# A change to a kernel

A Trainium2 kernel in Tile. Each change is traced through the code before it is run; then its result is given, and at the end why.

## The inputs

From the reference program:

~~~python
D_MODEL = 1024
BATCH = 1
SEQ = 512
DEPTH = 2
GRID_W = 64
CTX_LEN = 256
N_MIXERS = 2
N_FNET_LAYERS = (DEPTH + 1) // 2
N_RWKV_LAYERS = DEPTH // 2
N_VRES_LAYERS = N_RWKV_LAYERS - 1
FNET_GROUPS = 4
FNET_GROUP_DIM = D_MODEL // FNET_GROUPS
HEAD_SIZE = 64
N_HEADS = D_MODEL // HEAD_SIZE
D_DECAY_LORA = 64
D_AAA_LORA = 64
D_MV_LORA = 32
D_GATE_LORA = 128
N_DIRS = 2
N_EXPERTS = 16
D_EXPERT = 1024
CAPACITY_FACTOR = 2
NORM_EPS = 1e-6
LNX_EPS = 64e-5
CHUNK = 128
D_MIX = D_MODEL
GMLP_HEADS = 4
GMLP_HEAD_DIM = 64
GMLP_W = GMLP_HEADS * GMLP_HEAD_DIM
SSD_HEADS = 6
SSD_HEAD_DIM = 64
SSD_W = SSD_HEADS * SSD_HEAD_DIM
SSD_GROUPS = 2
SSD_STATE = 64
SSD_CONV = 4
SSD_XBC = SSD_W + 2 * SSD_GROUPS * SSD_STATE
MLA_HEADS = 6
MLA_NOPE = 64
MLA_ROPE = 32
MLA_V = 64
MLA_W = MLA_HEADS * MLA_V
MLA_Q_RANK = 384
MLA_KV_RANK = 256
ROPE_BASE = 10000.0
D_FF = 4 * D_MODEL
EPS = 1e-6
IN_WIDTHS = (2 * GMLP_W, SSD_W, SSD_XBC, SSD_HEADS, MLA_Q_RANK, MLA_KV_RANK, MLA_ROPE)
def setup_inputs(seed=0):
    out = dict(first_inputs(seed))
    for name, value in second_inputs(seed + 1).items():
        if name != "x":
            out[name + "_2"] = value
    return out
def setup_inputs(seed=0):
    import zlib
    import numpy as np
    out = dict(_drawn_inputs(seed))
    spreads = {}
    factors = {'ada_b': 3.055,
     'fnet_bo': 8.0,
     'rw_w1': 3.51,
     'rw_w2': 3.481,
     'rw_lnx_b': 8.0,
     'gmlp_v_norm_g_2': 8.0,
     'gmlp_b_s_2': 8.0,
     'ssd_conv_b_2': 2.832,
     'ssd_norm_g_2': 4.084,
     'mla_q_norm_g_2': 8.0,
     'mla_kv_norm_g_2': 8.0,
     'final_norm_g_2': 2.816}
    for name, (base, spread) in spreads.items():
        noise = np.random.default_rng([zlib.crc32(name.encode()), seed]).standard_normal(out[name].shape)
        drawn = base * np.exp(spread * noise) if base else spread * noise
        out[name] = __import__('jax').numpy.asarray(drawn.astype(out[name].dtype))
    for name, factor in factors.items():
        out[name] = (out[name] * factor).astype(out[name].dtype)
    return out
~~~

## The kernel

This version passes the check below. Parts that the changes do not touch are left out, as marked.

~~~python
import math
from contextlib import ExitStack, contextmanager
import numpy as np
import concourse.bass as bass
import concourse.tile as tile
from concourse import mybir
from concourse._compat import with_exitstack
F32 = mybir.dt.float32
F32R = mybir.dt.float32r
AF = mybir.ActivationFunctionType
ALU = mybir.AluOpType
AX = mybir.AxisListType
P = 128
D = 1024
KD = 8
T = 512
TC = 256
def _hilo(a):
    a = np.asarray(a, np.float64)
    u = a.astype(np.float32).view(np.uint32)
    hi = ((u + np.uint32(0x7FF) + ((u >> np.uint32(12)) & np.uint32(1))) & np.uint32(0xFFFFF000)).view(np.float32)
    lo = (a - hi.astype(np.float64)).astype(np.float32)
    ul = lo.view(np.uint32)
    lo = ((ul + np.uint32(0x7FF) + ((ul >> np.uint32(12)) & np.uint32(1))) & np.uint32(0xFFFFF000)).view(np.float32)
    return np.stack([hi, lo])
def _dft(n, scale, sin_sign=1.0):
    i = np.arange(n, dtype=np.float64)
    ang = 2.0 * np.pi * (np.outer(i, i) % n) / n
    return np.cos(ang) * scale, sin_sign * np.sin(ang) * scale
# ... lines 30 to 39 stand in the diff
    iotac = np.broadcast_to((np.arange(64)[None, :] - 32 * ((np.arange(4) // 2) % 2)[:, None]).reshape(1, 256), (P, 256))
    cx = (p % 64)[:, None]
    cc = (p % 32)[:, None]
    le = (p[:, None] <= p[None, :]).astype(np.float64)
    mbs = (le - 1.0) * 1e30
    out["k_misc"] = np.concatenate([ident, iota64, iotac, cx, cc, le, mbs, mbs.T], axis=1).astype(np.float32)
    t = np.arange(64)
    st = p[:, None] % 64
    masks = [st < t, st <= t, st >= t, st > t]
    reset = np.broadcast_to((np.arange(768) % 64 != 0)[None], (P, 768))
    blk = (p[:, None] // 64 == p[None] // 64)
    heads = (p[:, None] // 64 == np.arange(64)[None])
    out["k_rw"] = np.concatenate([reset] + masks + [blk, heads], axis=1).astype(np.float32)
    half = 16
    inv_freq = np.power(np.float32(10000.0), -np.arange(half, dtype=np.float32) / np.float32(half)).astype(np.float32)
    ang = (np.arange(T, dtype=np.float32)[None, :] * inv_freq[:, None]).astype(np.float32)
    c, s = np.cos(ang), np.sin(ang)
    out["k_rope"] = np.concatenate([np.tile(np.concatenate([c, c]), (4, 1)), np.tile(np.concatenate([-s, s]), (4, 1))], axis=1)
# ... lines 58 to 63 stand in the diff
    def __init__(self, ctx, tc, I):
        self.ctx, self.tc, self.nc, self.I = ctx, tc, tc.nc, I
        self.cp = ctx.enter_context(tc.tile_pool(name="cp", bufs=1))
        self.n = 0
        self.dq = 0
    def nm(self, s):
        self.n += 1
        return f"{s}_{self.n}"
    @contextmanager
    def slab(self, n, kb=2, wr=WR, ws=WS):
        with self.tc.tile_pool(name=self.nm("wp"), bufs=1) as wp, self.tc.tile_pool(name=self.nm("sl"), bufs=n) as sl, \
                self.tc.tile_pool(name=self.nm("ps"), bufs=8, space=bass.MemoryType.PSUM) as ps:
            self.wp, self.sl, self.NU, self.ps, self.wr, self.ws = wp, sl, n, ps, wr, ws
            yield
    def small(self, shape):
        return self.sl.tile(list(shape), F32, name=self.nm("s"), tag="s", bufs=12)
    def u(self, shape=(P, T), dt=F32, name="u"):
        return self.sl.tile(list(shape), dt, name=self.nm(name), tag="u", bufs=self.NU)
    def ur(self, shape=(P, T)):
        return self.u(shape, F32R, "r")
    def bank(self, tag="ps", bufs=8):
        return self.ps.tile([P, 512], F32, name=self.nm("b" + tag), tag=tag, bufs=bufs)
    def wraw(self, ap, k, n):
        t = self.wp.tile([P, k, n], F32, name=self.nm("wr"), tag="wr", bufs=self.wr)
        self.nc.sync.dma_start(t, ap)
        return t
    def wpair(self, shape):
        return [self.wp.tile(shape, F32R, name=self.nm(tag), tag=tag, bufs=self.ws) for tag in ("wh", "wl")]
    def wsplit(self, raw, pool=False):
        nc = self.nc
        hi, lo = self.wpair(list(raw.shape))
        nc.scalar.activation(hi, raw, AF.Copy)
        (nc.gpsimd if pool else nc.vector).tensor_sub(lo, raw, hi.bitcast(F32))
        return hi, lo
    def split(self, hi, lo, src, scale=None):
        nc = self.nc
        if scale is None:
            nc.scalar.activation(hi, src, AF.Copy)
            nc.vector.tensor_sub(lo, src, hi.bitcast(F32))
        else:
            nc.scalar.activation(hi, src, AF.Copy, scale=scale)
            nc.vector.scalar_tensor_tensor(lo, src, scale, hi.bitcast(F32), op0=ALU.mult, op1=ALU.subtract)
    def dense(self, W, n0, n1, moves, evac, K=D):
        kk = K // P
        Wv = W.rearrange("(k p) n -> p k n", p=P)
        for c0 in range(n0, n1, 256):
            c1 = min(c0 + 256, n1)
            js = list(range(0, c1 - c0, P))
            qs = [[self.bank() for _ in moves] for _ in js]
            for k0 in range(0, kk, 4):
                k1 = min(k0 + 4, kk)
                hi, lo = self.wsplit(self.wraw(Wv[:, k0:k1, c0:c1], k1 - k0, c1 - c0))
                for jj, j0 in enumerate(js):
                    j1 = min(j0 + P, c1 - c0)
                    for i, (xs, t) in enumerate(moves):
                        self.mm3(qs[jj][i][:j1 - j0, :t], [(hi[:, k - k0, j0:j1], lo[:, k - k0, j0:j1], xs[k][0], xs[k][1]) for k in range(k0, k1)],
                                 start=k0 == 0, stop=k1 == kk)
            for jj, j0 in enumerate(js):
                m = min(P, c1 - c0 - j0)
                for i, (xs, t) in enumerate(moves):
                    evac(i, (c0 + j0 - n0) // P, qs[jj][i][:m, :t], m)
    def mm3(self, q, parts, start=True, stop=True):
        nc = self.nc
        n = len(parts)
        for k, (wh, wl, xh, xl) in enumerate(parts):
            nc.tensor.matmul(q, wh, xh, start=start and k == 0, stop=False)
            nc.tensor.matmul(q, wh, xl, start=False, stop=False)
            nc.tensor.matmul(q, wl, xh, start=False, stop=stop and k == n - 1)
    def setup(self):
        nc, I, cp = self.nc, self.I, self.cp
        m = cp.tile([P, 450 + 3 * P], F32, name="misc")
# ... lines 135 to 138 left out
        self.ones = cp.tile([P, P], F32, name="ones")
        nc.vector.memset(self.ones, 1.0)
        self.router = []
        for i in range(2):
            r = cp.tile([P, KD, 16], F32, name=f"router{i}")
            nc.sync.dma_start(r, I["moe_router"][i].rearrange("(k p) e -> p k e", p=P))
            self.router.append(r)
        self.sel = cp.tile([16, 2, P], F32, name="sel")
        nc.sync.dma_start(self.sel, I["k_sel"].rearrange("e (j p) -> e j p", p=P))
        self.eps = cp.tile([P, 1], F32, name="eps")
        nc.vector.memset(self.eps, 1e-6)
        self.eps12 = cp.tile([P, 1], F32, name="eps12")
        nc.vector.memset(self.eps12, 1e-12)
        groups = [
            [("c", 8), ("c_ctx", 8), ("norm_g", 32), ("fnet_bo", 8), ("final_g", 8)],
            [("ada_b", 96), ("norm_mix_g_2", 16), ("norm_mlp_g_2", 16)],
            [("final_norm_g_2", 8), ("ssd_norm_g_2", 6), ("gmlp_v_norm_g_2", 4), ("mla_q_norm_g_2", 6),
             ("mla_kv_norm_g_2", 4), ("ssd_conv_w_2", 40), ("ssd_conv_b_2", 10)],
            [("rw_mix", 48), ("rw_w0", 16), ("rw_a0", 16), ("rw_kk", 8), ("rw_ka", 8), ("rw_rk", 8), ("rw_lnx_w", 8), ("rw_lnx_b", 8)],
        ]
        self.V = {}
        for gi, g in enumerate(groups):
            g = [e for e in g if e[0] in I]
            rows = sum(r for _, r in g)
            raw = self.u([P, P])
            o = 0
            for name, r in g:
                a = I[name]
                fl = a if len(a.shape) == 1 else a.rearrange({2: "a b -> (a b)", 3: "a b c -> (a b c)"}[len(a.shape)])
                nc.sync.dma_start(raw[o:o + r], fl.rearrange("(r p) -> r p", p=P))
                o += r
            q = self.bank()
            nc.tensor.transpose(q[:, :rows], raw[:rows], self.ident[:rows, :rows])
            col = cp.tile([P, rows], F32, name=f"vcol{gi}")
            nc.vector.tensor_copy(col, q[:, :rows])
            o = 0
            for name, r in g:
                self.V[name] = col[:, o:o + r]
                o += r
    def transpose_in(self, src, t, dst):
        nc = self.nc
        for a in range(t // P):
            for b in range(2):
                r = self.u()
                nc.sync.dma_start(r, src[a * P:(a + 1) * P, b * 512:(b + 1) * 512])
                q = self.bank()
                for k in range(4):
                    nc.tensor.transpose(q[:, k * P:(k + 1) * P], r[:, k * P:(k + 1) * P], self.ident)
                nc.scalar.activation(dst[:, 4 * b:4 * b + 4, a * P:(a + 1) * P], q.rearrange("p (k t) -> p k t", k=4), AF.Copy)
    def ada_prep(self):
        nc = self.nc
        cc = self.cp.tile([P, KD, 4], F32R, name="c4")
        s = self.u([P, KD, 2])
        nc.scalar.activation(s[:, :, 0], self.V["c"], AF.Silu)
        nc.scalar.activation(s[:, :, 1], self.V["c_ctx"], AF.Silu)
# ... lines 194 to 196 left out
        self.ada = [[None] * 6 for _ in range(2)]
    def ada_cols(self, layer, js):
        nc = self.nc
        Wv = self.I["ada_w"][layer].rearrange("(k p) n -> p k n", p=P)
        for j in js:
            row = [self.u([4, 512]) for _ in range(2)]
            for h in range(2):
                q = self.bank()
                for kp in range(4):
                    c0 = j * D + h * 512
                    hi, lo = self.wsplit(self.wraw(Wv[:, 2 * kp:2 * kp + 2, c0:c0 + 512], 2, 512))
                    for k2 in range(2):
                        k = 2 * kp + k2
                        nc.tensor.matmul(q[:4], self.c4[:, k], hi[:, k2], start=k == 0, stop=False)
                        nc.tensor.matmul(q[:4], self.c4[:, k], lo[:, k2], start=False, stop=k == KD - 1)
                nc.scalar.activation(row[h], q[:4], AF.Copy)
            q = self.bank()
            for k in range(KD):
                nc.tensor.transpose(q[:, 4 * k:4 * k + 4], row[k // 4][:, k % 4 * P:(k % 4 + 1) * P], self.ident[:4, :4])
            a4 = self.u([P, KD, 4])
            nc.vector.tensor_copy(a4, q[:, :32].rearrange("p (k c) -> p k c", c=4))
            r = self.cp.tile([P, KD, 2], F32, name=self.nm("ada"))
            nc.vector.tensor_add(r, a4[:, :, 0:2], a4[:, :, 2:4])
            b = self.V["ada_b"][:, layer * 48 + j * 8:layer * 48 + j * 8 + 8]
            nc.vector.tensor_add(r, r, b[:, :, None].to_broadcast([P, KD, 2]))
            self.ada[layer][j] = r
    def mod_vec(self, layer, which, s):
        nc = self.nc
        sc = self.ada[layer][3 * which + 1][:, :, s]
        sh = self.ada[layer][3 * which][:, :, s]
        g = self.V["norm_g"][:, (layer * 2 + which) * 8:(layer * 2 + which) * 8 + 8]
        A = self.cp.tile([P, KD], F32, name=self.nm("modA"))
        nc.vector.tensor_scalar_add(A, sc, 1.0)
        nc.vector.tensor_mul(A, A, g)
        B = self.cp.tile([P, KD], F32, name=self.nm("modB"))
        nc.vector.tensor_copy(B, sh)
        return A, B
    def rs(self, q, dim, t=T):
        nc = self.nc
        r = self.u()[:, :t]
        nc.scalar.activation(r, q, AF.Ln, bias=self.eps, scale=1.0 / dim)
        nc.scalar.activation(r, r, AF.Exp, scale=-0.5)
        return r
    def rsqrt(self, x, pool):
        nc = self.nc
        I32 = mybir.dt.int32
        y, w = [pool.tile(list(x.shape), F32, name=self.nm("nr"), tag="nr", bufs=4) for _ in range(2)]
        nc.vector.tensor_scalar(y.bitcast(I32), x.bitcast(I32), 1, None, op0=ALU.logical_shift_right)
        nc.vector.tensor_scalar(y.bitcast(I32), y.bitcast(I32), -1, 0x5F3759DF, op0=ALU.mult, op1=ALU.add)
        for i in range(4):
            nc.vector.tensor_mul(w, y, y)
            nc.vector.tensor_mul(w, w, x)
            nc.vector.tensor_scalar(w, w, -0.5, 1.5, op0=ALU.mult, op1=ALU.add)
            nc.vector.tensor_mul(x if i == 3 else y, y, w)
    def rstd(self, x, t):
        nc = self.nc
        q = self.bank()
        for k in range(KD):
            s = self.u()
            nc.scalar.activation(s[:, :t], x[:, k], AF.Square)
            nc.tensor.matmul(q[:, :t], self.ones, s[:, :t], start=k == 0, stop=k == KD - 1)
        return self.rs(q[:, :t], D, t)
    def modulate(self, x, t, A, B):
        nc = self.nc
        r = self.rstd(x, t)
        for k in range(KD):
            h = self.u()[:, :t]
            nc.vector.tensor_mul(h, x[:, k], r)
            nc.scalar.activation(h, h, AF.Identity, bias=B[:, k:k + 1], scale=A[:, k:k + 1])
# ... lines 266 to 319 stand in the diff
        cap = 2 * t // 16
        A, B = self.mod_vec(layer, 1, s)
        R = self.router[layer]
        hx = [[[self.ur() for _ in range(2)] for _ in range(nt)] for _ in range(2)]
        ql = self.bank()
        qt = None
        for k, h in self.modulate(x, t, A, B):
            nc.tensor.matmul(ql[:16, :t], R[:, k], h, start=k == 0, stop=k == KD - 1)
            if k % 4 == 0:
                qt = [self.bank() for _ in range(nt)]
            for a in range(nt):
                nc.tensor.transpose(qt[a][:, k % 4 * P:(k % 4 + 1) * P], h[:, a * P:(a + 1) * P], self.ident)
            if k % 4 == 3:
                for a in range(nt):
                    self.split(hx[0][a][k // 4], hx[1][a][k // 4], qt[a])
        lT = self.u([16, T])[:, :t]
        nc.scalar.activation(lT, ql[:16, :t], AF.Copy)
        lg = self.bank()
        for a in range(nt):
            nc.tensor.transpose(lg[:, 16 * a:16 * a + 16], lT[:, a * P:(a + 1) * P], self.ident[:16, :16])
        lv = lg[:, :16 * nt].rearrange("p (a e) -> p a e", e=16)
        st = self.small([P, 2, nt])
        mx, sm = st[:, 0], st[:, 1]
        nc.vector.tensor_reduce(mx, lv, axis=AX.X, op=ALU.max)
        aff = self.small([P, nt, 16])
        nc.vector.tensor_sub(aff, lv, mx[:, :, None].to_broadcast([P, nt, 16]))
        nc.scalar.activation(aff, aff, AF.Exp)
        nc.vector.tensor_reduce(sm, aff, axis=AX.X, op=ALU.add)
        nc.vector.reciprocal(sm, sm)
        nc.vector.tensor_mul(aff, aff, sm[:, :, None].to_broadcast([P, nt, 16]))
        q = self.bank()
        for a in range(nt):
# ... lines 352 to 354 left out
        for r in range(cap // 8):
            m8 = self.small([16, 8])
            nc.vector.max(m8, cur)
            nxt = self.u([16, T])[:, :t]
            nc.vector.match_replace(nxt, m8, cur, -1.0)
            cur = nxt
        mask = self.u([16, T])[:, :t]
        nc.vector.tensor_scalar(mask, cur, 0.0, None, op0=ALU.is_lt)
        slot, one = self.u([16, t]), self.u([16, t])
        nc.gpsimd.memset(one, 1.0)
        nc.vector.tensor_tensor_scan(slot, one, mask, 0.0, op0=ALU.mult, op1=ALU.add)
        nc.vector.tensor_mul(slot, slot, mask)
        nc.vector.tensor_scalar_add(slot, slot, -1.0)
        q = self.bank()
        for a in range(nt):
            nc.tensor.transpose(q[:, 16 * a:16 * a + 16], slot[:, a * P:(a + 1) * P], self.ident[:16, :16])
# ... lines 371 to 381 stand in the diff
        wg, wu, wd = I["moe_wg"][layer], I["moe_wu"][layer], I["moe_wd"][layer]
        M = P if two else 64
        XS, GT, YX, YC, HT = {}, {}, {}, {}, {}
        self.nsplit = 0
        def onehot(g):
            out = []
            for src, io in ((X, self.iota64[:, None, :].to_broadcast([P, 4, 64])),) + \
                    (((C, self.iotac.rearrange("p (e c) -> p e c", e=4)),) if two else ()):
                o = []
                sv = src["slotT"][:, :, 4 * g:4 * g + 4]
                for a in range(0, src["nt"], 2):
                    tl = self.ur([P, 2, 4, 64])
                    for i in range(2):
                        nc.vector.tensor_tensor(tl[:, i], sv[:, a + i, :, None].to_broadcast([P, 4, 64]), io, op=ALU.is_equal)
                        o.append(tl[:, i])
                out.append(o)
# ... lines 398 to 400 left out
        def gather(g, k, oh):
            q = self.bank()
            ks = slice(k % 4 * P, (k % 4 + 1) * P)
            for src, ohm, off in zip((X, C), oh, (0, 256)):
                m = 2 * src["nt"]
                i = 0
                for a in range(src["nt"]):
                    for hl in range(2):
                        nc.tensor.matmul(q[:, off:off + 256], src["hx"][hl][a][k // 4][:, ks], ohm[a].rearrange("p e c -> p (e c)"),
                                         start=i == 0, stop=i == m - 1, skip_group_check=True)
                        i += 1
            qx = q[:, :256].rearrange("p (e c) -> p e c", e=4)
            if not two:
                sh = self.ur([P, 4, 2, 64])
                self.split(sh[:, :, 0], sh[:, :, 1], qx)
                XS[g, k] = sh
                return
            sh, sl = self.pair([P, 4, M])
            qc = q[:, 256:].rearrange("p (e c) -> p e c", e=4)
            for par in range(2):
                for qq, o0 in ((qx, 64 * par), (qc, 64 - 64 * par)):
                    self.split(sh[:, par::2, o0:o0 + 64], sl[:, par::2, o0:o0 + 64], qq[:, par::2])
            XS[g, k] = (sh, sl)
        def gates(g, oh):
            q = self.bank()
            for el in range(4):
                e = 4 * g + el
                for src, ohm, r0 in zip((X, C), oh, (xcol(e), 64 - xcol(e))):
                    for a in range(src["nt"]):
                        nc.tensor.matmul(q[r0:r0 + 64, el:el + 1], ohm[a][:, el].bitcast(F32), src["aff"][:, a, e:e + 1],
                                         start=a == 0, stop=a == src["nt"] - 1, skip_group_check=True)
            gt = self.small([P, 4])
# ... lines 433 to 437 left out
        def work(n):
            for _ in range(min(n, len(jobs))):
                jobs.pop(0)()
        def proj(W, e, hs, ls, after=None):
            qs = [self.bank() for _ in range(2)]
            Wv = W[e].rearrange("(k p) n -> p k n", p=P)
            for k in range(KD):
                raw = self.wraw(Wv[:, k:k + 1], 1, D)
                self.nsplit += 1
                wh, wl = self.wsplit(raw, pool=self.nsplit % self.PSPLIT == 0)
                ops = [(a, wh) for a in hs(k)] + [(a, wl) for a in ls(k)]
                for i, (a, w) in enumerate(ops):
                    for h in range(2):
                        nc.tensor.matmul(qs[h][:a.shape[1]], a, w[:, 0, h * 512:(h + 1) * 512], start=k == 0 and i == 0,
                                         stop=k == KD - 1 and i == len(ops) - 1, skip_group_check=True)
                if after is not None:
                    after(k)
                work(self.JOBS)
            return qs
        def fold(q, r0=0):
            s = self.u()
            o = 64 - r0
            nc.scalar.activation(s[r0:r0 + 64], q[o:o + 64], AF.Copy)
            nc.vector.tensor_add(s[r0:r0 + 64], s[r0:r0 + 64], q[r0:r0 + 64])
            return s
        def ops_of(tl, el):
            if two:
                return [tl[0][:, el], tl[1][:, el]], [tl[0][:, el]]
            return [tl[:, el].rearrange("p a c -> p (a c)")], [tl[:, el, 0]]
        def gate(e):
            g, el = divmod(e, 4)
            qg = proj(wg, e, lambda k: ops_of(XS[g, k], el)[0], lambda k: ops_of(XS[g, k], el)[1])
            hid = [self.u() if two else fold(q) for q in qg]
# ... lines 471 to 473 left out
        def up(e, hid):
# ... lines 475 to 482 left out
            for h in range(2):
                nc.vector.tensor_mul(hid[h][:M], hid[h][:M], qu[h][:M] if two else fold(qu[h])[:M])
            def turn(h):
# ... lines 486 to 489 left out
                if two:
                    HT[e].append(self.pair([P, 4, M]))
# ... lines 492 to 515 left out
        def scatter(src, s, Y, e0, cvec):
# ... lines 517 to 524 left out
            def one(k):
                yh, yl = Y[k // 4]
                ks = slice(k % 4 * P, (k % 4 + 1) * P)
# ... lines 528 to 532 left out
        def add(e):
# ... lines 534 to 551 left out
    def rwkv_project(self, x, c, sc):
        nc, I, V = self.nc, self.I, self.V
# ... lines 554 to 557 left out
        for s, (src, t, o) in enumerate(((c, TC, 0), (x, T, TC))):
            A, B = self.mod_vec(1, 0, 1 - s)
# ... lines 560 to 591 left out
                nc.vector.scalar_tensor_tensor(m, xx[k][:, o:], V["rw_mix"][:, 8 * j + k:8 * j + k + 1], hs[k][:, o:], op0=ALU.mult, op1=ALU.add)
# ... lines 593 to 598 left out
        only = ((TC, T),)
        def lora1(X, raw, parts, func):
            hi, lo = self.wsplit(raw)
            out = u3(F32R), u3(F32R)
            for (o, t), (xs, _) in zip(parts, moves(X, parts)):
                q = self.bank()
                self.mm3(q[:, :t], [(hi[:, k], lo[:, k], xs[k][0], xs[k][1]) for k in range(KD)])
                src = q[:, :t]
                if func is not None:
                    f = self.u([P, T])[:, :t]
                    nc.scalar.activation(f, q[:, :t], func)
                    src = f
                self.split(out[0][:, o:o + t], out[1][:, o:o + t], src)
            return out
        def lora2(W, hid, base, dst):
            raw = self.wraw(W.rearrange("d j n -> (d j) n")[:, None, :], 1, D)
            hi, lo = self.wsplit(raw)
# ... lines 616 to 624 left out
        def stage1(W):
            raw = self.wp.tile([P, KD, P], F32, name=self.nm("wr"), tag="wr", bufs=self.wr)
# ... lines 627 to 632 left out
                nc.vector.scalar_tensor_tensor(m, xx[k][:, o:], V["rw_mix"][:, 8 * j + k:8 * j + k + 1], hs[k][:, o:], op0=ALU.mult, op1=ALU.add)
# ... lines 634 to 643 left out
        def evk(i, n, q, rows):
# ... lines 645 to 648 left out
            if i == 1:
                nc.sync.dma_start(sc["k"][n], kt[n])
                kkv = V["rw_kk"][:, n:n + 1]
                sq, kk = u3(), u3()
# ... lines 653 to 674 left out
        raw = self.wraw(I["rw_g1"][0].rearrange("(k p) n -> p k n", p=P), KD, P)
        hid = lora1(X, raw, only, AF.Sigmoid)
        self.dense(I["rw_g2"][0], 0, D, [([(hid[0][:, TC:], hid[1][:, TC:])], T)], ev("g"), K=P)
    def rwkv_scan(self, sc):
        nc, tc, V, I = self.nc, self.tc, self.V, self.I
# ... lines 680 to 684 left out
        with ExitStack() as es:
            rp = es.enter_context(tc.tile_pool(name="rk", bufs=1))
            self.ps = es.enter_context(tc.tile_pool(name="rkps", bufs=1, space=bass.MemoryType.PSUM))
            def tl(shape, tag, bufs, dt=F32):
# ... lines 689 to 697 left out
            M = rp.tile([112, 32, 32], F32, name="lnM")
# ... lines 699 to 758 left out
            def early(p, rT):
# ... lines 760 to 765 left out
                ks = tl([P, T], "t2", 4)
# ... lines 767 to 885 left out
            def chain(S, before):
# ... lines 887 to 898 left out
                def one(step):
                    cd = (step, 3 - step if step < 4 else 15 - step)
                    qs = [self.bank("ch", CH) for _ in range(2)]
# ... lines 902 to 979 left out
            E = {0: early(0, project(0))}
# ... lines 981 to 990 left out
    def rwkv_out(self, x, sc):
        nc = self.nc
        g1 = self.ada[1][2][:, :, 0]
        H = []
# ... lines 995 to 1013 left out
    def prep2(self):
        nc, I, cp = self.nc, self.I, self.cp
        def bc(name, n, ap):
            tl = cp.tile([P, n], F32, name=name)
# ... lines 1018 to 1030 left out
    def layer2(self, l, x):
        nc, I = self.nc, self.I
        V = self.V
        Win = I["w_in_2"][l]
        mix = [None] * 8
        H = self.xsplit(x, V["norm_mix_g_2"][:, 8 * l:8 * l + 8])
# ... lines 1037 to 1039 left out
        raw = self.wp.tile([P, KD, 70], F32, name=self.nm("wr"), tag="wr", bufs=self.wr)
        for d0, d1, s0 in ((0, 32, 2182), (32, 48, 2198), (48, 64, 2182), (64, 70, 1536)):
            nc.sync.dma_start(raw[:, :, d0:d1], Wv[:, :, s0:s0 + d1 - d0])
        hi, lo = self.wsplit(raw)
# ... lines 1044 to 1061 left out
        H = self.xsplit(x, gm)
# ... lines 1063 to 1065 left out
        for part in range(4):
            F = []
# ... lines 1068 to 1079 left out
    def xsplit(self, x, g):
        H = []
# ... lines 1082 to 1085 left out
    def mla(self, l, mv, r, Win, krope, cosT, sinT, mix):
        nc, I, V = self.nc, self.I, self.V
        out = {}
        for name, n0, nt in (("q", 1542, 3), ("kv", 1926, 2)):
# ... lines 1090 to 1092 left out
            def ev(i, n, q, rows, nt=nt, C=C, qq=qq, g=g):
                c = self.u()
                nc.vector.tensor_mul(c, q, r)
                sq = self.u()
# ... lines 1097 to 1113 left out
        for h in range(6):
            if h % 2 == 0:
                raw = self.wraw(Wq[:, :, 96 * h:96 * h + 192], 3, 192).rearrange("p k (h n) -> p k h n", h=2)
# ... lines 1117 to 1121 left out
            hi, lo = qh[:, :, h % 2], ql[:, :, h % 2]
            q = self.bank()
            self.mm3(q, [(hi[:, k], lo[:, k], Cq[k][0], Cq[k][1]) for k in range(3)])
            qT, qs = self.u(), self.u()
# ... lines 1126 to 1130 left out
            hi, lo = kh[:, :, hs], kl[:, :, hs]
# ... lines 1132 to 1169 left out
    def ssd(self, l, mv, r, Win, sm, mix):
        nc, I, V = self.nc, self.I, self.V
        cp = self.cp
# ... lines 1173 to 1193 left out
        def sm46(name):
            return cp.tile([P, 4, 6], F32, name=name, tag=name, bufs=1)
# ... lines 1196 to 1201 left out
        nc.scalar.activation(e, e, AF.Exp, scale=-1.0)
# ... lines 1203 to 1234 left out
        for g in range(2):
            q = self.bank()
            gr = slice(64 * g, 64 * g + 64)
            for c in range(4):
                cs = slice(c * P, (c + 1) * P)
# ... lines 1240 to 1260 left out
        for i in range(3):
            qy = self.bank()
            for hh in range(2):
# ... lines 1264 to 1266 left out
                o = slice(64 * hh, 64 * hh + 64)
# ... lines 1268 to 1274 left out
                for c in range(4):
                    cs = slice(c * P, (c + 1) * P)
                    nc.vector.scalar_tensor_tensor(w[:, cs], q[:, cs], acol[:, c, h:h + 1], self.mbs, op0=ALU.subtract, op1=ALU.add)
                nc.scalar.activation(w, w, AF.Exp)
                for c in range(4):
                    cs = slice(c * P, (c + 1) * P)
                    nc.vector.scalar_tensor_tensor(w[:, cs], w[:, cs], dt[:, c, h:h + 1], cbt[g][:, cs], op0=ALU.mult, op1=ALU.mult)
                for c in range(4):
                    cs = slice(c * P, (c + 1) * P)
                    nc.tensor.matmul(qy[o, cs], xt[c][:, 64 * h:64 * h + 64], w[:, cs], start=True, stop=c == 0, skip_group_check=True)
                    if c:
                        nc.tensor.matmul(qy[o, cs], hp[c - 1][gr, h % 3], cs_[gr, cs], start=False, stop=True, skip_group_check=True)
            y = self.u()
            nc.vector.scalar_tensor_tensor(y, xb[i], self.dsk[:, l, i:i + 1], qy, op0=ALU.mult, op1=ALU.add)
            nc.vector.tensor_mul(y, y, zs[i])
            s = self.u()
            nc.scalar.activation(s, y, AF.Square)
            yt.append(y)
# ... lines 1293 to 1299 left out
        gn = V["ssd_norm_g_2"][:, 3 * l:3 * l + 3]
        rr = [self.rs(q0, 192), self.rs(q1, 192)]
        for i, a, b, g in ((0, 0, 128, 0), (1, 0, 64, 0), (1, 64, 128, 1), (2, 0, 128, 1)):
            nc.vector.scalar_tensor_tensor(yt[i][a:b], yt[i][a:b], gn[a:b, i:i + 1], rr[g][a:b], op0=ALU.mult, op1=ALU.mult)
        for i in range(3):
            mix[2 + i] = self.pair()
            self.split(mix[2 + i][0], mix[2 + i][1], yt[i])
    def gmlp(self, l, mv, r, Win, mix):
        nc, I, V = self.nc, self.I, self.V
        uv = []
        def ev(i, n, q, rows):
            uv.append(self.u())
            nc.vector.tensor_mul(uv[n], q, r)
            nc.scalar.activation(uv[n], uv[n], AF.Gelu_apprx_tanh)
        self.dense(Win, 0, 512, mv, ev)
# ... lines 1315 to 1326 left out
        sq = []
        for i in range(2):
            sq.append(self.u())
            nc.scalar.activation(sq[i], uv[2 + i], AF.Square)
        rv = self.rs(self.colsum(sq), 256)
        gv = V["gmlp_v_norm_g_2"][:, 2 * l:2 * l + 2]
        for i in range(2):
            nc.vector.scalar_tensor_tensor(uv[2 + i], uv[2 + i], gv[:, i:i + 1], rv, op0=ALU.mult, op1=ALU.mult)
        vt = []
        for c in range(4):
            q = self.bank()
            for i in range(2):
                nc.tensor.transpose(q[:, i * P:(i + 1) * P], uv[2 + i][:, c * P:(c + 1) * P], self.ident)
            vt.append(self.u([P, 2, P]))
            nc.scalar.activation(vt[c], q[:, :256].rearrange("p (i d) -> p i d", i=2), AF.Copy)
        for i in range(2):
            q = self.bank()
            for hh in range(2):
                for c in range(4):
                    nc.tensor.matmul(q[64 * hh:64 * hh + 64, c * P:(c + 1) * P], vt[c][:, i, 64 * hh:64 * hh + 64], wst[:, 2 * i + hh],
                                     start=True, stop=True, skip_group_check=True)
# ... lines 1348 to 1350 left out
            nc.vector.tensor_mul(m2, m2, uv[i])
            mix[i] = self.pair()
            self.split(mix[i][0], mix[i][1], m2)
    def norm_inplace(self, x, g):
        r = self.rstd(x, T)
        for k in range(KD):
            self.nc.vector.scalar_tensor_tensor(x[:, k], x[:, k], g[:, k:k + 1], r, op0=ALU.mult, op1=ALU.mult)
    def store_out(self, x, t, dst):
        nc = self.nc
        for a in range(t // P):
            for b in range(2):
                o = self.u()
                q = self.bank()
                for k in range(4):
                    nc.tensor.transpose(q[:, k * P:(k + 1) * P], x[:, 4 * b + k, a * P:(a + 1) * P], self.ident)
                nc.scalar.activation(o, q, AF.Copy)
                nc.sync.dma_start(dst[a * P:(a + 1) * P, b * 512:(b + 1) * 512], o)
@with_exitstack
def tile_model(ctx, tc, I, out):
    K = _K(ctx, tc, I)
    dp = ctx.enter_context(tc.tile_pool(name="dr", bufs=1, space=bass.MemoryType.DRAM))
    sc = K.rwkv_scratch(dp)
    flat = "p k t -> p (k t)"
    with tc.tile_pool(name="xc", bufs=1) as xp:
        xT = xp.tile([P, KD, T], F32, name="xT")
        cT = xp.tile([P, KD, TC], F32, name="cT")
# ... lines 1377 to 1391 stand in the diff
            K.rwkv_project(xT, cT, sc)
    K.rwkv_scan(sc)
    with tc.tile_pool(name="xc2", bufs=1) as xp, K.slab(58, wr=5):
        xT = xp.tile([P, KD, T], F32, name="xT")
        nc.sync.dma_start(xT.rearrange(flat), sc["x"])
        K.rwkv_out(xT, sc)
        K.moe(1, [(xT, T)])
        K.norm_inplace(xT, K.V["final_g"])
        K.layer2(0, xT)
# ... lines 1401 to 1407 stand in the diff
        "mla_q_norm_g_2", "mla_w_qb_2", "mla_kv_norm_g_2", "mla_w_kvb_2", "w_out_2", "norm_mlp_g_2", "mlp_w1_2", "mlp_w2_2",
        "final_norm_g_2"]
_OUTS = [((1, 512, 1024), "float32")]
def kernel(**inputs):
    import numpy as _np
    import concourse.bacc as _bacc
    import concourse.tile as _tile
    from concourse import mybir as _mybir
# ... lines 1416 to 1422 stand in the diff
    (shape, dtype), = _OUTS
    out = nc.dram_tensor("out_0_dram", shape, _mybir.dt.from_np(_np.dtype(dtype)), kind="ExternalOutput").ap()
    with _tile.TileContext(nc, schedule_with_timeline_sim=True) as tc:
        tile_model(tc, args, out)
    r = _run(nc, [arrays], core_ids=[0])
    return r.results[0]["out_0_dram"]
~~~

## The check

Each version is built for the chip and then run in the instruction-level simulator with its race detector on. The run must end, and the outputs must be finite and agree with the reference within bounds. A version can fail by a data race, a semaphore race, a deadlock, NaN or inf, wrong values, a read of memory that it has not written, or a refusal by the build. The simulator fills memory that was never written with NaN and refuses most reads of bytes that still belong to an earlier tile. Tile gives a tile its slot at its first write; tiles of one tag take their slots in the order in which the code first writes them, while other ready work may be reordered; a deadlock over slots is found when the kernel is built.

## Change 1, to the kernel above

~~~diff
--- before.py
+++ after.py
@@ -30,10 +30,16 @@
 def _shape_constants():
     out = {}
     c, s = _dft(256, 1.0 / 16.0)
-    out["k_cs"] = _hilo(np.concatenate([c, s], axis=1).reshape(2, P, 512))
+    even = np.arange(256) % 2 == 0
+    k = np.concatenate([c[:, :P], s[:, :P]], axis=1)
+    k[:, 0] = even / 16.0
+    k[:, P] = (1 - even) / 16.0
+    out["k_cs"] = _hilo(k.reshape(2, P, 256))
     for n in (T, TC):
-        c, s = _dft(n, 1.0 / math.sqrt(n), -1.0)
-        out[f"k_t{n}"] = _hilo(np.stack([c, s]).reshape(2, n // P, P, n))
+        c, s = _dft(n, 1.0 / 16.0, -1.0)
+        c[0] = (np.arange(n) % 2 == 0) / 16.0
+        out[f"k_t{n}"] = _hilo(np.stack([c[:n // 2], s[:n // 2]]).reshape(2, n // 256, P, n))
+    out["k_odd"] = (np.arange(T) % 2 / 16.0)[None]
     p = np.arange(P)
     ident = np.eye(P)
     iota64 = np.broadcast_to(np.arange(64)[None], (P, 64))
@@ -58,6 +64,15 @@
     e = np.arange(16)[:, None]
     out["k_sel"] = np.concatenate([p[None] // 64 - e, np.array([1, 3, 0, 2])[p[None] // 32] - e], axis=1).astype(np.float32)
     return {k: np.ascontiguousarray(v, dtype=np.float32) for k, v in out.items()}
+def _layouts(a):
+    out = {}
+    for name, t in (("x", T), ("ctx", TC)):
+        out[name + "_rev"] = a[name][0][[t // 2] + list(range(t - 1, t // 2, -1))]
+    rows = []
+    for g in range(0, D, 256):
+        rows += list(range(g, g + P + 1)) + list(range(g + 255, g + P, -1))
+    out["fnet_wo_rows"] = a["fnet_wo"][0][rows]
+    return {k: np.ascontiguousarray(v) for k, v in out.items()}
 class _K:
     WR, WS = 7, 4
     PSPLIT, JOBS = 3, 1
@@ -266,54 +281,125 @@
             yield k, h
     def pair(self, shape=(P, T)):
         return self.ur(shape), self.ur(shape)
-    def fnet(self, s, x, t):
-        nc, tc, I = self.nc, self.tc, self.I
-        nt = t // P
-        cs = [[self.ur() for _ in range(2)] for _ in range(2)]
-        for h in range(2):
-            for k in range(2):
-                nc.gpsimd.dma_start(cs[h][k], I["k_cs"][h, k])
-        w = 512 // t
-        tb = [[[None] * nt for _ in range(2)] for _ in range(2)]
-        for h in range(2):
+    def fold(self, src, rev, t):
+        nc = self.nc
+        nh = t // 256
+        ss = self.small([P, 2 * nh])
+        raw = []
+        for a in range(nh):
+            raw.append([])
+            for i, s in enumerate((src, rev)):
+                raw[a].append([self.u() for _ in range(2)])
+                for h in range(2):
+                    nc.sync.dma_start(raw[a][i][h], s[a * P:(a + 1) * P, h * 512:h * 512 + 512])
+        part = self.small([P, 2 * nh, 2])
+        for a in range(nh):
+            for i in range(2):
+                for h in range(2):
+                    sq = self.u()
+                    nc.scalar.activation(sq, raw[a][i][h], AF.Square, accum_out=part[:, 2 * a + i, h:h + 1])
+        nc.vector.tensor_add(ss, part[:, :, 0], part[:, :, 1])
+        nc.vector.tensor_scalar(ss, ss, 1.0 / D, 1e-6, op0=ALU.mult, op1=ALU.add)
+        self.rsqrt(ss, self.sl)
+        out = []
+        for a in range(nh):
+            out.append([])
+            for h in range(2):
+                p, m = raw[a][0][h], raw[a][1][h]
+                nc.scalar.activation(m, m, AF.Copy, scale=ss[:, 2 * a + 1:2 * a + 2])
+                d = self.u()
+                r = ss[:, 2 * a:2 * a + 1]
+                nc.vector.scalar_tensor_tensor(d, p, r, m, op0=ALU.mult, op1=ALU.subtract)
+                nc.vector.scalar_tensor_tensor(p, p, r, m, op0=ALU.mult, op1=ALU.add)
+                pr = []
+                for v in (p, d):
+                    pr.append(self.pair())
+                    self.split(*pr[-1], v)
+                out[a].append(pr)
+        return out
+    def table(self, ap, shape):
+        t = self.ur(shape)
+        self.nc.sync.dma_start(t, ap.bitcast(F32R))
+        return t
+    def dft_tokens(self, E, t):
+        nc, I = self.nc, self.I
+        nh = t // 256
+        tb = [[[self.table(I[f"k_t{t}"][hl, v, a], [P, t]) for hl in range(2)] for v in range(2)] for a in range(nh)]
+        odd = self.table(I["k_odd"][:, :t], [1, t])
+        out = []
+        for k in range(KD):
+            h, ks = k // 4, slice(k % 4 * P, k % 4 * P + P)
+            out.append([])
             for v in range(2):
-                for a in range(0, nt, w):
-                    tl = self.ur([P, w, t])
-                    nc.gpsimd.dma_start(tl, I[f"k_t{t}"][h, v, a:a + w].rearrange("k p n -> p k n"))
-                    for i in range(w):
-                        tb[h][v][a + i] = tl[:, i]
+                q = self.bank()
+                if v == 0:
+                    for hl in range(2):
+                        nc.tensor.matmul(q[:, :t], E[0][h][1][hl][0:1, ks], odd, start=hl == 0, stop=False)
+                self.mm3(q[:, :t], [(E[a][h][v][0][:, ks], E[a][h][v][1][:, ks], *tb[a][v]) for a in range(nh)], start=v == 1)
+                o = self.u()[:, :t]
+                nc.scalar.activation(o, q[:, :t], AF.Copy)
+                out[k].append(o)
+        return out
+    def dft_features(self, s, G, t, cs):
+        nc = self.nc
         A, B = self.mod_vec(0, 0, s)
-        H = []
-        for k, h in self.modulate(x, t, A, B):
-            H.append(self.pair([P, t]))
-            self.split(H[k][0], H[k][1], h)
+        Bs = self.cp.tile([P, KD], F32, name=self.nm("modBs"))
+        nc.vector.tensor_scalar_mul(Bs, B, math.sqrt(t))
+        nc.vector.tensor_scalar_mul(A, A, 16.0 / math.sqrt(t))
         F = []
         for g in range(4):
-            uv = []
-            for a in range(nt):
-                q = self.bank()
-                ts = slice(a * P, (a + 1) * P)
-                self.mm3(q, [(H[2 * g + k][0][:, ts], H[2 * g + k][1][:, ts], cs[0][k], cs[1][k]) for k in range(2)])
-                uv.append(self.pair())
-                self.split(uv[a][0], uv[a][1], q)
-            for j in range(2):
-                q = self.bank()
-                parts = []
-                for a in range(nt):
-                    for v in range(2):
-                        o = v * 256 + j * P
-                        parts.append((uv[a][0][:, o:o + P], uv[a][1][:, o:o + P], tb[0][v][a], tb[1][v][a]))
-                self.mm3(q[:, :t], parts)
+            H = []
+            for k in (2 * g, 2 * g + 1):
+                ak = A[:, k:k + 1]
+                g0 = self.small([P, 1])
+                nc.vector.scalar_tensor_tensor(g0, G[k][0][:, 0:1], ak, Bs[:, k:k + 1], op0=ALU.mult, op1=ALU.add)
+                H.append([])
+                for v in range(2):
+                    hi, lo = self.pair([P, t])
+                    self.split(hi, lo, G[k][v], ak)
+                    if v == 0:
+                        nc.vector.tensor_copy(hi[:, 0:1], g0)
+                        nc.vector.tensor_sub(lo[:, 0:1], g0, hi[:, 0:1].bitcast(F32))
+                    H[-1].append((hi, lo))
+            qs = [self.bank()[:, :t] for _ in range(2)]
+            for v in range(2):
+                self.mm3(qs[v], [(cs[0][:, k, v * P:v * P + P], cs[1][:, k, v * P:v * P + P], *H[k][v]) for k in range(2)])
+            for i, (k, hl) in enumerate(((0, 0), (0, 1), (1, 0), (1, 1))):
+                nc.tensor.matmul(qs[1][0:1], cs[0][:, k, P:P + 1], H[k][0][hl], start=i == 0, stop=i == 3, skip_group_check=True)
+            e, d = self.u()[:, :t], self.u()[:, :t]
+            nc.scalar.activation(e, qs[0], AF.Copy)
+            nc.vector.tensor_sub(d, e, qs[1])
+            nc.vector.tensor_add(e, e, qs[1])
+            for f in (e, d):
                 F.append(self.pair([P, t]))
-                self.split(F[-1][0], F[-1][1], q[:, :t])
-        g1 = self.ada[0][2][:, :, s]
-        gb = self.cp.tile([P, KD], F32, name=self.nm("gb"))
-        nc.vector.tensor_mul(gb, g1, self.V["fnet_bo"])
+                self.split(*F[-1], f)
+        return F
+    def fnet_out(self, streams, F):
+        nc = self.nc
+        g1 = [self.ada[0][2][:, :, s] for s in range(2)]
+        gb = [self.cp.tile([P, KD], F32, name=self.nm("gb")) for _ in range(2)]
+        for s in range(2):
+            nc.vector.tensor_mul(gb[s], g1[s], self.V["fnet_bo"])
         def evac(i, n, q, rows):
+            x, t = streams[i]
             y = self.u()[:, :t]
-            nc.scalar.activation(y, q, AF.Identity, bias=gb[:, n:n + 1], scale=g1[:, n:n + 1])
+            nc.scalar.activation(y, q, AF.Identity, bias=gb[i][:, n:n + 1], scale=g1[i][:, n:n + 1])
             nc.vector.tensor_add(x[:, n], x[:, n], y)
-        self.dense(I["fnet_wo"][0], 0, D, [(F, t)], evac)
+        self.dense(self.I["fnet_wo_rows"], 0, D, [(F[s], streams[s][1]) for s in range(2)], evac)
+    def fnet(self, streams):
+        I = self.I
+        src = [(I["x"][0], I["x_rev"]), (I["ctx"][0], I["ctx_rev"])]
+        E = self.fold(*src[0], T)
+        G = [self.dft_tokens(E, T)]
+        self.ada_cols(0, [1, 0])
+        E = self.fold(*src[1], TC)
+        G.append(self.dft_tokens(E, TC))
+        cs = [self.table(I["k_cs"][hl].rearrange("k p n -> p k n"), [P, 2, 256]) for hl in range(2)]
+        for s, (x, t) in enumerate(streams):
+            self.transpose_in(src[s][0], t, x)
+        F = [self.dft_features(s, G[s], t, cs) for s, (x, t) in enumerate(streams)]
+        self.ada_cols(0, [2])
+        self.fnet_out(streams, F)
     def route(self, layer, s, x, t):
         nc, I = self.nc, self.I
         nt = t // P
@@ -371,11 +457,13 @@
         slotT = self.small([P, nt, 16])
         nc.vector.tensor_copy(slotT, q[:, :16 * nt].rearrange("p (a e) -> p a e", e=16))
         return dict(hx=hx, aff=aff, slot=slot, slotT=slotT, t=t, nt=nt, x=x)
-    def moe(self, layer, streams):
+    def moe(self, layer, streams, between=None):
         nc, tc, I = self.nc, self.tc, self.I
         two = len(streams) == 2
         sel = self.sel
         st = [self.route(layer, s, x, t) for s, (x, t) in enumerate(streams)]
+        if between is not None:
+            between()
         X = st[0]
         C = st[1] if two else None
         g2 = [self.ada[layer][5][:, :, s] for s in range(2)]
@@ -1377,15 +1465,10 @@
         with K.slab(55):
             K.setup()
             K.prep2()
-            K.transpose_in(I["x"][0], T, xT)
-            K.transpose_in(I["ctx"][0], TC, cT)
             K.ada_prep()
-            K.ada_cols(0, [1, 0, 2])
-            K.fnet(0, xT, T)
-            K.fnet(1, cT, TC)
+            K.fnet([(xT, T), (cT, TC)])
             K.ada_cols(0, [4, 3, 5])
-            K.ada_cols(1, [1, 0, 2, 4, 3, 5])
-            K.moe(0, [(xT, T), (cT, TC)])
+            K.moe(0, [(xT, T), (cT, TC)], lambda: K.ada_cols(1, [1, 0, 2, 4, 3, 5]))
         with K.slab(36, 3):
             nc = tc.nc
             nc.sync.dma_start(sc["x"], xT.rearrange(flat))
@@ -1401,7 +1484,7 @@
         K.layer2(1, xT)
         K.norm_inplace(xT, K.V["final_norm_g_2"])
         K.store_out(xT, T, out[0])
-_INS = ["x", "c", "ctx", "c_ctx", "ada_w", "ada_b", "norm_g", "fnet_wo", "fnet_bo", "rw_mix", "rw_wr", "rw_wk", "rw_wv", "rw_wo",
+_INS = ["x", "c", "ctx", "c_ctx", "ada_w", "ada_b", "norm_g", "fnet_bo", "rw_mix", "rw_wr", "rw_wk", "rw_wv", "rw_wo",
         "rw_w0", "rw_w1", "rw_w2", "rw_a0", "rw_a1", "rw_a2", "rw_g1", "rw_g2", "rw_kk", "rw_ka", "rw_rk", "rw_lnx_w", "rw_lnx_b",
         "moe_router", "moe_wg", "moe_wu", "moe_wd", "final_g", "norm_mix_g_2", "w_in_2", "gmlp_v_norm_g_2", "gmlp_w_s_2",
         "gmlp_b_s_2", "ssd_conv_w_2", "ssd_conv_b_2", "ssd_dt_bias_2", "ssd_a_log_2", "ssd_d_2", "ssd_norm_g_2",
@@ -1416,7 +1499,7 @@
     from concourse.bass_utils import run_bass_kernel_spmd as _run
     nc = _bacc.Bacc("TRN2", target_bir_lowering=False, num_devices=1)
     arrays, args = {}, {}
-    for name, a in [(n, inputs[n]) for n in _INS] + list(_shape_constants().items()):
+    for name, a in [(n, inputs[n]) for n in _INS] + list(_shape_constants().items()) + list(_layouts(inputs).items()):
         a = _np.ascontiguousarray(a)
         arrays[f"in_{name}_dram"] = a
         args[name] = nc.dram_tensor(f"in_{name}_dram", a.shape, _mybir.dt.from_np(a.dtype), kind="ExternalInput").ap()
~~~

### Trace

1. The diff in order.
   - `_shape_constants`: `k_cs` becomes [2,2,P,256], `k_t512` becomes [2,2,2,P,512], `k_t256` becomes [2,2,1,P,256], and `k_odd` is new, [1,512].
   - `_layouts`: `x_rev`, `ctx_rev`, `fnet_wo_rows` become new DRAM inputs.
   - `fold`: raw token loads in tag `u`, statistics in tag `s`, tag `nr` through `rsqrt`, split pairs in `u`.
   - `table`: an F32R tile of tag `u`, filled by `nc.sync.dma_start`.
   - `dft_tokens`: one bank and one `u` output per (k, v).
   - `dft_features`: banks `qs`, pairs `H` and `F`, cp tiles `modBs`.
   - `fnet_out`: one dense over both streams. `fnet` reorders the work.
   - `moe`: a callback between routing and `X = st[0]`.
   - `tile_model`, `_INS` and the argument loop follow the new inputs.

2. `_layouts` indices. For t = 512 the list is 256, then 511 down to 257: 1 + 255 = 256 rows. For t = 256 it is 128, then 255 down to 129: 128 rows. `fold` reads `s[a*P:(a+1)*P]` with nh = 2 or 1, which ends exactly at the last row. `fnet_wo_rows` takes g..g+128 (129 rows) and g+255..g+129 (127 rows), so 256 per group. No index leaves its array. Whether `inputs` holds numpy arrays at the list indexing is not visible, so nothing is rested on it.

3. Token transform. Does pairing row n with t-n keep the middle row right? Row 0 pairs x[0] with x[t/2]. `c[0]` is 1/16 at even outputs, which takes p0 = x0 + xh. `k_odd` is 1/16 at odd outputs and multiplies `E[0][h][1][hl][0:1, ks]`, which is d0 = x0 - xh. That is the true cosine sum for each parity. The sine row 0 is zero. The factor 1/16 is exact, so one odd table is enough. In the bank the v = 0 group starts at hl = 0 and `mm3(..., start=v == 1)` continues it; for v = 1, mm3 starts it. The accumulation closes.

4. Scale and bias. `A` is multiplied by 16/sqrt(t), which turns 1/16 into 1/sqrt(t). The constant B contributes only at frequency 0, with t/sqrt(t) = sqrt(t), and `Bs` adds exactly that to column 0 of v = 0. After `self.split(hi, lo, G[k][v], ak)` column 0 of hi and then of lo is rewritten from `g0`, both before the matmuls. These are tracked tile accesses.

5. Feature transform. Column P of `cs` is the odd-channel table, and the v = 1 pass multiplies it by the sine data, so row 0 of `qs[1]` first holds a wrong sum. Is it replaced? The next four matmuls write `qs[1][0:1]` with `start=i == 0`. The Trainium skill's PSUM page says that start clears bits, not data, over the bank and the written quadrant, and overwrites the named output. Row 0 is overwritten, i = 1..3 accumulate on it, and rows 1..31 keep their data because nothing else writes them. Then row 0 of `e` is even + odd (feature 0) and of `d` even - odd (feature 128). Other rows give f and 256 - f, matching the order in step 2. Each of `tensor_sub(d, e, qs[1])` and `tensor_add` takes one PSUM input. Values close.

6. Slots of tag `u`, 55 in this slab. Stream T in `fold`: raw 8 (2*2*2), plus short-lived `sq` and `d`, plus 16 pair tiles. In `dft_tokens`: E 16, tables 2*2*2 = 8, odd 1, outputs 16, so 41. Stream ctx: G 16 held, E 8, tables 4, odd 1, outputs 16, so 45. In `dft_features`, first group: G 32, `cs` 2, H 8, e and d 2, F 4, total 48. Each group frees 4 G tiles and adds 4 F tiles, so a middle group and the last one also peak near 48. For s = 1, F of stream 0 (16) replaces its G (16): 48 again. No cycle over slots. Tag `s` in `fold` holds `ss` and `part`; 12 suffice.

7. `ada` order. `mod_vec(0, 0, s)` reads entries 1 and 0, which `ada_cols(0, [1, 0])` fills between the streams. `fnet_out` reads entry 2 after `ada_cols(0, [2])`. In `moe`, entries 4, 3, 5 of layer 0 come before it, and the layer 1 columns run in `between()`. Routing then holds 16 + 8 = 24 `hx` tiles and a few more, and each `ada_cols` turn needs 3. This closes.

8. Statistics in `fold`. `accum_out=part[:, 2*a+i, h:h+1]` covers all columns: 2*2*2 = 8 for T, 4 for ctx. Their sum over h gives `ss`, then 1/D and 1e-6. `rsqrt` writes its result to x at i = 3. Every byte is written before the read.

9. The table DMA as an instruction. Old form: `nc.gpsimd.dma_start(cs[h][k], I["k_cs"][h, k])`, an F32 source into an F32R tile on the GpSimd queue. New form: `t = self.ur(shape)` with dtype F32R, then `self.nc.sync.dma_start(t, ap.bitcast(F32R))`. Does the bitcast on the source make both dtypes equal and so remove the cast? The Trainium skill's DMA page answers this case: a float32r source is read as float32, so a float32r destination always casts, and a cast during DMA belongs to SWDGE only, enforced at build time. The source's F32R label therefore does not help. The destination `t` stays F32R because nothing bitcasts it. SP is HWDGE.

10. Is there another path around step 9? `wraw` uses sync, but its tile is F32 and the F32R pair is written by `activation` and `tensor_sub`. The raw loads in `fold` go into `self.u()`, F32. Only `table` puts an F32R destination on the sync queue. Its first call is in `dft_tokens(E, T)` for `k_t512`, reached unconditionally while instructions are built, ahead of any simulation. Later calls for `k_odd` and `k_cs` have the same form.

11. Weighing. Indices, transform algebra, PSUM flags, slot counts and `ada` order all close. The one fault found is the sync-queue DMA into a float32r tile, which rests on a build rule and does not depend on a schedule. It would be met before anything runs. The remaining doubt is whether the builder compares the bitcast source dtype literally. The forecast is a refusal by the build at the first `table` call.

Verdict before the run: the build refuses it (chance of passing: 30 in 100).

### Result

The version was refused by the build.

~~~text
ValueError: only gpsimd can initiate dmas that cast (dtypes that differ, or float32r to float32r), but attempted to cast in_=AP(tensor=DRamTensorHandle(name='in_k_t512_dram', shape=VecI64([2, 2, 2, 128, 512]), dtype=dt.float32r, base_partition=0, manual_sbuf_range=None, manual_base_name=None, donated_from=None), offset=0, ap=[[512, 128], [1, 512]], const_val=None, runtime_checks=(), dep_tracking_offset=None) to out=AP(tensor=Tile(name='r_53_266', shape=VecI64([128, 512]), dtype=dt.float32r, base_partition=0, manual_sbuf_range=None, manual_base_name=None, donated_from=None), offset=0, ap=[[512, 128], [1, 512]], const_val=None, runtime_checks=(), dep_tracking_offset=None)
  line 1469, in tile_model: K.fnet([(xT, T), (cT, TC)])
  line 393, in fnet: G = [self.dft_tokens(E, T)]
  line 327, in dft_tokens: tb = [[[self.table(I[f"k_t{t}"][hl, v, a], [P, t]) for hl in range(2)] for v in range(2)] for a in range(nh)]
  line 322, in table: self.nc.sync.dma_start(t, ap.bitcast(F32R))
~~~

## Trying a fix

Step 9 found this: the message's `in_k_t512_dram`, bitcast to float32r, meets the float32r tile `r_53_266` in `table`, line 322, on `nc.sync`. The repair puts this casting load on GpSimd, with the float32 source; `table` is the only such place, serving `k_odd` and `k_cs` too.

~~~diff
--- before.py
+++ after.py
@@ -320,5 +320,5 @@
     def table(self, ap, shape):
         t = self.ur(shape)
-        self.nc.sync.dma_start(t, ap.bitcast(F32R))
+        self.nc.gpsimd.dma_start(t, ap)
         return t
     def dft_tokens(self, E, t):
~~~

The patched line has the form the passing version used for its tables: a float32 source into a float32r tile from GpSimd. All four tables go through it, so the refusal ends. Slot counts stay at the trace's peak of about 48 of 55. What remains open lies behind the refusal: the one-row float32r matmuls on `odd` and `qs[1][0:1]`, the restarted group in that bank, and the callback in `moe`. A pass is more likely than not. Chance of passing: 77 in 100.

The patched version passed the check.

The pass confirms the cause and that the one-row matmuls, the restarted group and the callback in `moe` meet the check; the patched version was not run on a chip. The patch cures the fault: the cast is issued by the queue that may cast, with no added waits in the code. It gives up the move of the table loads to the sync queue and keeps the rest of the change.

## Why change 1 failed

What decides is that the queue must suit the destination dtype: a float32r destination casts even from a source labelled float32r, and a cast during DMA is SWDGE work. The Trainium skill's DMA page gives this rule, and the build enforces it. Before the change, `nc.gpsimd.dma_start` loaded the tables of `fnet` into float32r tiles, which protected the same kind of transfer.

On a chip. The build refuses this version, so no program exists and nothing reaches a chip.

The trace in hindsight. Step 9 decided the case, and step 10 placed it at the first call, for `k_t512`. The recounts hold: 41, 45 and 48 slots of 55, and 256 rows per group in `fnet_wo_rows`. The result settles the doubt in step 11: the builder treats float32r to float32r as a cast. Steps 3 to 8 could not be tested in the refused version. The patched version alters only the queue and the source dtype in `table`, so its pass bears on that algebra, those flags and those slot counts together, without proving each step alone. The pass also shows that the list indexing in `_layouts`, left open in step 2, works on the inputs of the check.

To carry over. When a DMA moves from the gpsimd queue to sync or scalar, check whether it casts: it does where the dtypes differ or the destination is float32r, and bitcasting the DRAM source to float32r leaves it a cast, which only gpsimd may start. Keep such a DMA on gpsimd, or make it one that does not cast, for instance by loading a plain float32 tile and letting compute engines write the float32r one.
